# A change to a kernel

A Trainium2 kernel in raw Bass. Each change is traced through the code before it is run; then its result is given, and at the end why.

## The inputs

From the reference program:

~~~python
D_MODEL = 1024
BATCH = 1
SEQ = 512
DEPTH = 2
GRID_W = 64
CTX_LEN = 256
QBLK = 128
ROPE_THETA = 10000.0
EPS = 1e-6
POOL_GROUPS = 4
POOL_CH = 64
POOL_DIM = POOL_GROUPS * POOL_CH
POOL_WINDOWS = (2, 4, 8, 16)
HEAD_DIM = 64
GQA_HEADS = 12
GQA_KV_HEADS = 4
GQA_GROUP = GQA_HEADS // GQA_KV_HEADS
GQA_Q_DIM = GQA_HEADS * HEAD_DIM
GQA_KV_DIM = GQA_KV_HEADS * HEAD_DIM
L0_IN = POOL_DIM + GQA_Q_DIM + 2 * GQA_KV_DIM
L0_MIX = POOL_DIM + GQA_Q_DIM
MLA_HEADS = 8
MLA_NOPE = 64
MLA_ROPE = 32
MLA_QK = MLA_NOPE + MLA_ROPE
MLA_V = 64
MLA_Q_LORA = 384
MLA_KV_LORA = 256
NA_HEADS = 8
NA_HEAD_DIM = 64
NA_DIM = NA_HEADS * NA_HEAD_DIM
NA_ROWS = 8
NA_COLS = 16
L1_IN = MLA_Q_LORA + MLA_KV_LORA + MLA_ROPE + 3 * NA_DIM
L1_MIX = MLA_HEADS * MLA_V + NA_DIM
FFN_DIM = -(-8 * D_MODEL // (3 * 256)) * 256
DEPTH_2 = 1
N_HEADS = D_MODEL // HEAD_DIM
N_MOBA = N_HEADS // 4
N_FOX = (N_HEADS - N_MOBA) // 2
N_DIL = N_HEADS - N_MOBA - N_FOX
N_ALIBI = N_MOBA + N_DIL
def setup_inputs(seed=0):
    out = dict(first_inputs(seed))
    for name, value in second_inputs(seed + 1).items():
        if name != "x":
            out[name + "_2"] = value
    return out
def setup_inputs(seed=0):
    import zlib
    import numpy as np
    out = dict(_drawn_inputs(seed))
    spreads = {}
    factors = {'l0_norm_mix': 3.039,
     'l0_pool_scale': 3.076,
     'l0_q_gain': 8.0,
     'l0_k_gain': 8.0,
     'l1_norm_mix': 6.691,
     'l1_mla_q_a_gain': 8.0,
     'l1_mla_kv_a_gain': 4.081,
     'l1_mla_q_gain': 8.0,
     'l1_mla_k_gain': 8.0,
     'l1_na_q_gain': 8.0,
     'l1_na_k_gain': 8.0,
     'l1_na_rpb': 8.0,
     'attn_norm_2': 2.983,
     'q_gain_2': 6.324,
     'k_gain_2': 6.273,
     'out_gain_2': 37.494,
     'mlp_norm_2': 10.606}
    for name, (base, spread) in spreads.items():
        noise = np.random.default_rng([zlib.crc32(name.encode()), seed]).standard_normal(out[name].shape)
        drawn = base * np.exp(spread * noise) if base else spread * noise
        out[name] = jnp.asarray(drawn.astype(out[name].dtype))
    for name, factor in factors.items():
        out[name] = (out[name] * factor).astype(out[name].dtype)
    return out
~~~

## The kernel

This version passes the check below. Parts that the changes do not touch are left out, as marked.

~~~python
from contextlib import ExitStack
import numpy as np
import concourse.bass as bass
from concourse import mybir
ALU = mybir.AluOpType
ACT = mybir.ActivationFunctionType
F32 = mybir.dt.float32
F32R = mybir.dt.float32r
AX_X = mybir.AxisListType.X
P = 128
D = 1024
KD = D // P
TX, TC = 512, 256
T = TX + TC
# ... lines 15 to 29 left out
RING = 4
X_ONLY = ((0, TX),)
X_CTX = ((0, TX), (TX, TC))
def shape_tables():
# ... lines 34 to 62 left out
    for g, w in enumerate(POOL_W):
        for lo_t, n in ((0, TX), (TX, TC)):
            t = np.arange(n)
            cnt = np.clip(t - w // 2 + w, 0, n) - np.clip(t - w // 2, 0, n)
# ... lines 67 to 88 left out
FFN_CHUNKS = split_width(FFN // P, 8)
FFN_CHUNKS0 = [(0, 2)] + [(2 + f0, nf) for f0, nf in split_width(FFN // P - 2, 4)]
SLOTS = {0: 4, 1: 4}
LOW_WORDS = T + 2 * TX + 2 * T + 5 * T
LOW_AT = (4096, 5632, 4864, 6400, 0, 1792, 2560, 3328)
FF2_CHUNKS = split_width(FF2 // P, 8)
def build(nc, A, out):
    with ExitStack() as ctx:
# ... lines 97 to 106 left out
        raw = sb("raw", [P, RING, KD, P])
# ... lines 108 to 118 left out
        low_plain = nc.alloc_sbuf_tensor_at("low_plain", [P, LOW_WORDS], F32, offset=at_low)
# ... lines 120 to 145 left out
        def part(base, at, *dims):
            n = int(np.prod(dims))
            v = base[:, at:at + n]
            if len(dims) == 1:
                return v
            return v.rearrange("p (a b) -> p a b", a=dims[0])
# ... lines 152 to 233 left out
        landed = [sem(f"landed{i}") for i in range(RING)]
        raw_free = [sem(f"raw_free{i}") for i in range(RING)]
# ... lines 236 to 240 left out
        plan = {}
        cnt = {"r": 0, "u": 0, "g": 0, "a": 0, "p": 0, "pair": 0, "w4": None}
# ... lines 243 to 249 left out
        ring_total = []
        unit_ring = []
        def use_ring(n_dmas=1):
            r = cnt["r"]
            cnt["r"] += 1
            before = ring_total[r - RING] if r >= RING else 0
            ring_total.append(before + 16 * n_dmas)
            return r
        def plan_unit(key, split=True, n_dmas=1, r=None):
            if r is None:
                r = use_ring(n_dmas)
            u = None
            if split:
                u = cnt["u"]
                cnt["u"] += 1
                unit_ring.append(r)
            plan[key] = (u, r, cnt["g"])
            cnt["g"] += 1
        def plan_aux(key, group=None):
            if group is None:
                group = cnt["g"]
                cnt["g"] += 1
            plan[key] = (cnt["a"], group)
# ... lines 273 to 283 stand in the diff
            plan_aux(("xin", m))
        for i in (1, 2):
            for q in range(4):
                plan["ada", 0, i, q] = (None, None, cnt["g"])
            cnt["g"] += 1
            if i == 1:
# ... lines 290 to 299 left out
        def plan_hosted_norm(n):
            early, late = HOSTED[n]
# ... lines 302 to 310 left out
        def plan_inputs(st, units, vts, sums, two=(), ada=(), deferred=None, rings=()):
            seq = []
            open_group = None
            early = None
            for n in range(len(units) + 2):
                if n < len(units):
                    plan_unit((st, "U", n), True, 2 if n in two else 1, rings[n] if n < len(rings) else early)
                    early = None
# ... lines 319 to 329 left out
                elif n < len(ada) and ada[n]:
                    early = use_ring(2 if n + 1 in two else 1)
# ... lines 332 to 347 left out
        at = 0
        for name, n in (("c", 8), ("c_ctx", 8), ("an2", 8), ("mn2", 8), ("pscale", 2), ("qa", 3), ("kva", 2),
                        ("og2", 8), ("q2", 8), ("k2", 8), ("q0", 1), ("k0", 1), ("nq", 1), ("nk", 1),
# ... lines 351 to 359 left out
        for i in range(2):
            S0[i] = item(i, k0T[:, i], vc("k0"), T, blk64, rope=True)
        for t, n in enumerate(L0_Q):
            a = 6 * (t // 3) + t % 3
            L0_COLS[n] = [(256 + HD * a, HD), (256 + HD * (a + 3), HD)]
            S0[n] = item(2 + t, q0T[:, t], vc("q0"), T, blk64, rope=True)
# ... lines 366 to 374 stand in the diff
        plan_aux(("pool", 0))
        plan_aux(("pool", 1))
        def plan_square(key, ada=()):
            early = None
            n_dmas = 5 if key == ("wout", 0) else 1
            for m in range(KD):
                plan_unit(key + (m,), n_dmas=n_dmas, r=early)
                early = None
# ... lines 383 to 389 stand in the diff
        def plan_section(l, c, first, tiles):
            sec = dict(l=l, c=c, first=first, pairs=tiles // 2, p0=cnt["p"], pair0=cnt["pair"], u=cnt["u"],
                       base=2 * wslot(cnt["u"]), g=cnt["g"], sets=[], tiles=CHUNKS[l][c][0],
                       opening=not any(("sec", l, i) in plan for i in range(c)))
            for i in range(sec["pairs"]):
                for kind in ("gate", "up"):
                    sec["sets"].append(dict(kind=kind, p=cnt["p"], pair=cnt["pair"], tile=first + 2 * i,
                                            before=cnt["w4"], r=(use_ring(), use_ring())))
                    cnt["w4"] = sec["sets"][-1]["r"][0]
                    cnt["p"] += 1
                cnt["pair"] += 1
            if SLOTS[l] == 4 and 7 * len(sec["sets"]) % 4:
                flips.append(cnt["u"])
# ... lines 403 to 415 left out
        FAST = (0, 1)
        CHUNKS = {0: FFN_CHUNKS0 if 0 in FAST else FFN_CHUNKS, 1: FFN_CHUNKS}
# ... lines 418 to 593 left out
        PA1 = take_plain(Pairs("att1", latent_units(), 4, 1, 1, T, X_ONLY))
# ... lines 595 to 599 left out
        for n in range(PA3.n + 9):
# ... lines 601 to 614 left out
            if 3 <= n < PA3.n + 3:
                PA3.take(("pv", n - 3))
        PH = {}
        def stage_sems(st, *names):
            for n in names:
                PH[st, n] = sem(f"{st}_{n}")
        stage_sems("set", "means", "inv", "xact", "gain", "rest", "xnorm", "cload", "ones", "staged", "cond", "tables", "zero", "rows", "cols", "xload", "padrow", "pad", "poolw", "poolz",
                   "silu", "b", "icnt", "band", "steps", "mats", "cszero", "mod", "halves", "tri")
        stage_sems("staged", *[f"{i}{q}" for i in (1, 2, 3) for q in range(4)])
        stage_sems("in0", "pooling", "pooled", "pooly", "pooldone")
        stage_sems("in1", "kr")
        stage_sems("in2", "fg", "cum", "evac", "gate")
        stage_sems("norm5", "inv")
        stage_sems("latent", "hi", "lo")
# ... lines 629 to 634 stand in the diff
            for i, name in enumerate(names):
                s = sem(name)
                total = 0
                for st, counts in stages:
                    PH[st, name.split("_")[-1]] = s
                    BASE[st, name.split("_")[-1]] = total
                    total += counts[i]
        def input_counts(sums, vts):
            n = len(sums)
            stops = sum(1 for it in sums.values() if it["stop"])
            ropes = sum(1 for it in sums.values() if it["rope"])
# ... lines 646 to 649 left out
        shared_sems(("pair_scores", "pair_max", "pair_prob", "pair_turned", "pair_pta", "pair_ptd", "pair_pv", "pair_ofree",
                     "pair_rs", "pair_rst", "pair_rsm", "pair_rb", "pair_nrm", "pair_hi", "pair_lo"),
                    [(C.st, (C.n, 2 * C.n, 2 * C.n, len(C.by), C.n_act, C.n_dve, C.n, len(C.use), C.tiles, C.tiles, C.tiles)
                      + (C.tiles * len(C.spread),) * 2 + n_split) for C, n_split in ((PA0, (12, 12)), (PA1, (0, 0)), (PA2, (4, 4)), (PA3, (8, 8)))])
        stage_sems("att3", "slope", "foxtab", "cumrow", "foxrow", "rowfree", "square", "added", "gsum", "gcopy", "gstd",
                   "gdiag", "gspread", "scaled", "gated", "slopetab")
        shared_sems(("res_x", "res_sq", "res_ssq"), [("res0", (4, 0, 0))] + [(f"res{i}", (KD,) * 3) for i in range(1, 6)])
        shared_sems(("norm_std", "norm_diag", "norm_tmp", "norm_hi", "norm_h"), [(f"norm{i}", (1, 1, KD, KD, KD)) for i in range(6)])
        shared_sems(("ffn_act", "ffn_prod", "ffn_hi", "ffn_lo"),
                    [(f"ffn{i}", ((2 if i in FAST else n // P),) * 2 + (n // P,) * 2)
                     for i, n in enumerate((FFN, FFN, FF2))])
        stage_sems("fast", "sum", "hi", "lop", "lod", "done", "copy", "out", "silu", "hid", "full", "tsum", "thi", "tlo")
        flat_scr = scr[:].rearrange("p a b -> p (a b)")
        W1, W2, W4 = (part(flat_scr, 3072 + 512 * i, 4, P) for i in range(3))
# ... lines 664 to 669 stand in the diff
            if s >= 4:
                return part(low, LOW_AT[7] + (0 if w is whi else 3 * 512) + 512 * (s - 4), 4, P)
            return w[:, s // 2, 4 * (s % 2):4 * (s % 2) + 4, :]
        def slot_of(sec, i):
            i -= 7 * sec["p0"]
            if SLOTS[sec["l"]] == 7:
                return i % 7 if i % 7 >= 4 else (sec["base"] + i % 7) % 4
            return (sec["base"] + i) % 4
        def blocks(st):
            r1, r2 = (raw[:, r % RING] for r in st["r"])
# ... lines 680 to 704 left out
        def t_sum(l, a, half):
            return low_pair(low_plain, half, *T_AT[a]) if l == 0 else full_pair(1, half, *T_AT[a])
# ... lines 707 to 709 left out
            hi, lo, k = T_ROWS[a]
            k += 2 * half
            return hi[:, k:k + 2, TX:T], lo[:, k:k + 2, TX:T]
        def t_piece(l, a, j):
            return tuple(v[:, j % 2] for v in t_pieces(l, a, j // 2))
        def when(what, count):
# ... lines 716 to 721 stand in the diff
                return raw_free[r % RING], r // RING + 1
            return unit_done, u + 1 + 4 * j
        def auxiliary(key):
            return aux_done, plan[key][0] + 1
        def group_of(key):
            return plan[key][-1]
# ... lines 728 to 731 left out
        def ps(key, n=T, rows=P):
# ... lines 733 to 735 left out
        def _(sp):
# ... lines 737 to 740 left out
            def load_ada(l, i, q):
                w = A[f"l{l}_ada_w"].rearrange("(k p) n -> p k n", p=P)
                r = plan["ada", l, i, q][1]
                if r >= RING:
                    sp.wait_ge(raw_free[r % RING], r // RING)
                sp.dma_start(raw[:, r % RING].rearrange("p (a b) c -> p a (b c)", a=2),
                             w[:, 2 * q:2 * q + 2, 512 * i:512 * i + 512]).then_inc(landed[r % RING], 16)
            with nc.allow_non_contiguous_dma(reason="small vectors"):
# ... lines 749 to 751 left out
                sp.dma_start(ident, A["mats"][:, 0]).then_inc(PH["set", "cond"], 16)
                sp.wait_ge(*when(("set", "zero"), 1))
                for key, src in (("c", two("c", P)), ("c_ctx", rows_of("c_ctx"))):
                    sp.dma_start(vrow[VC[key]:VC[key] + KD, 1, :], src).then_inc(PH["set", "cond"], 16)
                for q in range(RING):
                    load_ada(0, 0, q)
                sp.dma_start(ones_d, A["mats"][:, 1]).then_inc(PH["set", "ones"], 16)
# ... lines 759 to 761 left out
                for name in ("l0_ada_b", "l0_norm_mix", "l0_norm_ffn", "l1_ada_b", "l1_norm_mix", "l1_norm_ffn"):
                    n = A[name].shape[0] // P
                    sp.dma_start(vrow[at:at + n, 0, :], rows_of(name)).then_inc(PH["set", "rows"], 16)
                    at += n
                for key, src in (("an2", two("attn_norm_2", P)),
# ... lines 767 to 772 left out
                    sp.dma_start(vrow[VC[key]:VC[key] + n, 1, :], src).then_inc(PH["set", "rows"], 16)
                for key, name in (("q0", "l0_q_gain"), ("k0", "l0_k_gain"), ("nq", "l1_na_q_gain"), ("nk", "l1_na_k_gain")):
                    for i in range(2):
                        sp.dma_start(vrow[VC[key]:VC[key] + 1, 1, HD * i:HD * i + HD],
                                     A[name].rearrange("(a p) -> a p", a=1)).then_inc(PH["set", "rows"], 16)
                for key, name in (("mq", "l1_mla_q_gain"), ("mk", "l1_mla_k_gain")):
                    sp.dma_start(vrow[VC[key]:VC[key] + 1, 1, 0:HD],
                                 A[name].rearrange("(a p) -> a p", a=1)[:, 0:HD]).then_inc(PH["set", "rows"], 16)
                for q in range(4):
                    load_staged(2, q)
            def columns(name):
                return A[name].rearrange("(k p) n -> p k n", p=P)
            def load(r, blocks, j=0, rows=KD):
                if r >= RING:
                    sp.wait_ge(raw_free[r % RING], r // RING + j)
                at = 0
                for src, width in blocks:
                    ins = sp.dma_start(raw[:, r % RING, 0:rows, at:at + width], src)
                    ins.then_inc(landed[r % RING], 16)
# ... lines 792 to 798 stand in the diff
                    if n == 0 or n > len(ada_groups) or ada_groups[n - 1] in (None, LAST_GAIN):
                        load(plan[st, "U", n][1], [(w[:, :, c:c + m], m) for c, m in cols[n]])
                    if n < len(hosted):
                        ada(*hosted[n])
                    if st == "in0" and n == 1:
                        for q in range(4):
                            load_staged(3, q)
                        sp.dma_start(mats[:, 2:6], A["mats"][:, 2:6]).then_inc(PH["set", "mats"], 16)
                    if n < len(ada_groups) and ada_groups[n] not in (None, LAST_GAIN):
                        load(plan[st, "U", n + 1][1], [(w[:, :, c:c + m], m) for c, m in cols[n + 1]])
                        ada(*ada_groups[n])
            def square_with_ada(key, w, rows, ada_groups):
                def tile(m):
                    if key == ("wout", 0):
                        paired_rows(m)
# ... lines 814 to 822 stand in the diff
                r = plan["wout", 0, m][1]
                cols = slice(P * m, P * m + P)
                heads = A["l0_w_out"][POOL_ROWS:, :].rearrange("(g h j p) n -> h p g j n", g=2, h=2, j=3)
                if r >= RING:
                    sp.wait_ge(raw_free[r % RING], r // RING)
                sp.dma_start(raw[:, r % RING, 0:2, :], columns("l0_w_out")[:, 0:2, cols]).then_inc(landed[r % RING], 16)
                for h in range(2):
                    for g in range(2):
                        sp.dma_start(raw[HD * h:HD * h + HD, r % RING, 2 + 3 * g:5 + 3 * g, :],
                                     heads[h][:, g, :, cols]).then_inc(landed[r % RING], 16)
            def relative_rows(t):
                with nc.allow_non_contiguous_dma(reason="small table"):
                    for head in (2 * t, 2 * t + 1):
                        for r in range(TX // GRID):
                            src = bass.AP(pad_dram.tensor, (head * 15 + 7 - r) * 47, [[1, 16], [47, 8], [1, 32]])
                            sp.dma_start(rpb_rows[16 * r:16 * r + 16, head % 4].rearrange("p (a b) -> p a b", a=8),
# ... lines 839 to 864 left out
            def ffn(l, ups, down, chunks):
                for c, (f0, nf) in enumerate(chunks):
                    per = 4 // len(ups)
                    hosted = HOSTED[1 + 2 * l] if c == 0 and l < 2 else ()
                    done = 1 if hosted else 0
# ... lines 870 to 875 left out
                    r0 = plan["up", l, c, 4 * done][1]
                    with sp.Fori(0, nf // per - done) as j:
                        for b in range(4):
                            w = ups[b % len(ups)]
                            m = f0 + per * done + b // len(ups)
                            load(r0 + b, [(w[:, :, bass.ds((j * per + m) * P, P)], P)], j)
                    if l == 0 and c == len(chunks) - 1:
                        square_with_ada(("down", l, c), down[:, f0:f0 + nf], nf, ADA_DOWN0)
                        continue
                    r0 = plan["down", l, c, 0][1]
                    with sp.Fori(0, 2) as j:
                        for b in range(4):
                            load(r0 + b, [(down[:, f0:f0 + nf, bass.ds((j * 4 + b) * P, P)], P)], j, rows=nf)
# ... lines 889 to 894 stand in the diff
            inputs("in1", "l1_w_in", L1_COLS, hosted=HOSTED[2])
            for i, (w, width) in enumerate(((wq[:, 0], 768), (wq[:, 1], 768), (wq[:, 2], 768), (wkv[:, 0], 1024))):
                r = LATW[i]
# ... lines 898 to 908 stand in the diff
            square_matrix("w_out_2", 2)
            up2 = A["w_up_2"].rearrange("a (k p) n -> p (a k) n", p=P)
            down2 = A["w_down_2"].rearrange("a (k p) n -> p (a k) n", p=P)
            ffn(2, [up2], down2, FF2_CHUNKS)
            for t in range(4):
                sp.wait_ge(*when(("fin", "copy"), t + 1))
                sp.dma_start(out[0, P * t:P * t + P, :], ostage[:, t, :]).then_inc(PH["fin", "out"], 16)
            sp.wait_ge(*when(("fin", "out"), 64))
        @block.gpsimd
        def _(pool):
# ... lines 919 to 923 left out
            with nc.allow_non_contiguous_dma(reason="small table"):
                pool.dma_start(zrow[0:NAH * 15, :], A["l1_na_rpb"].rearrange("h r c -> (h r) c")).then_inc(PH["set", "padrow"], 16)
# ... lines 926 to 930 left out
            def lower(u, j=0):
                r = unit_ring[u]
                kh = half_tiles(u)
                for half, k in enumerate((0, kh)):
# ... lines 935 to 937 left out
                    ins.then_inc(raw_free[r % RING] if half else lo_half, 1)
# ... lines 939 to 947 left out
            def fast_lowers(sec):
                for st in sec["sets"]:
                    p = st["p"]
                    a11, a12, a21, a22 = blocks(st)
                    for q, src in ((0, a11), (1, a12), (6, a22)):
                        s = slot_of(sec, 7 * p + q)
                        pool.wait_ge(PH["fast", "hi"], 7 * p + q + 1)
                        if q == 6:
                            pool.wait_ge(PH["fast", "lod"], 3 * p + 3)
                        ins = pool.tensor_tensor(half_slot(wlo, s), src, half_slot(whi, s).bitcast(F32), ALU.subtract)
                        if q == 6:
                            ins.then_inc(raw_free[st["r"][1] % RING], 1)
                        else:
                            ins.then_inc(PH["fast", "lop"], 1)
# ... lines 962 to 985 left out
            def local_tables():
                for t in range(4):
                    for h in range(2):
                        slot = (2 * t + h) % 4
                        if t < 2:
                            if h == 0:
                                pool.wait_ge(*when(("att1", "scores"), 4 * (t + 1)))
# ... lines 993 to 1121 left out
        def _(act):
            n_split = cnt["u"]
            def upper(u, j=0):
                r = unit_ring[u]
                act.wait_ge(landed[r % RING], ring_total[r] + 16 * j)
# ... lines 1127 to 1135 left out
            def fast_upper(sec, i):
# ... lines 1137 to 1139 left out
                if q == 0:
                    r = st["r"][0]
                    act.wait_ge(landed[r % RING], ring_total[r])
                elif 2 <= q <= 5:
                    act.wait_ge(PH["fast", "sum"], 4 * p + (2, 1, 3, 4)[q - 2])
                act.activation(half_slot(whi, slot_of(sec, i)), (a11, a12, W2, W1, a21, W4, a22)[q],
                               ACT.Copy).then_inc(PH["fast", "hi"], 1)
            def fast_next(sec, i):
# ... lines 1148 to 1150 left out
                elif i < end + 4:
                    u, half = sec["u"] + (i - end) // 2, (i - end) % 2
                    if half == 0:
                        r = unit_ring[u]
                        act.wait_ge(landed[r % RING], ring_total[r])
                    upper_half(u, half)
            def fast_section(sec):
                l, n = sec["l"], FAST_N[sec["l"]]
                h, s1, mid, sg, hid = fast_parts(n)
                done, out = PH["fast", "done"], PH["fast", "out"]
                def hidden_tiles(st, i):
                    act.wait_ge(PH["fast", "hid"], 2 * st["pair"] + 2)
# ... lines 1163 to 1166 left out
                for at, st in enumerate(sec["sets"]):
                    p = st["p"]
                    b1 = banks(sec, st)[0]
                    for q in range(7):
                        act.wait_ge(done, 7 * p + q + 1)
                        if q == 0:
# ... lines 1173 to 1176 left out
                            act.activation(s1, b1, ACT.Copy).then_inc(PH["fast", "copy"], 1)
                        fast_next(sec, 7 * p + q + SLOTS[l])
                        if st["kind"] == "up" and q == 0:
                            act.wait_ge(out, 4 * (p - 1) + 4)
                            act.activation(sg, sg, ACT.Silu).then_inc(PH["fast", "silu"], 1)
# ... lines 1182 to 1185 left out
            def fast_operands(l, half):
                for at, a in enumerate(T_ORDER):
                    act.wait_ge(PH["fast", "tsum"], T_BEFORE[l] + 4 * half + (4 if l == 0 else at + 1))
                    act.activation(t_pieces(l, a, half)[0], t_sum(l, a, half), ACT.Copy).then_inc(PH["fast", "thi"], 1)
            def fast_ffn(l, chunks, ranges, last_i):
# ... lines 1191 to 1194 left out
                for c, (f0, nf) in enumerate(chunks):
# ... lines 1196 to 1215 left out
                    for m in range(KD):
                        act.wait_ge(*product_of(("down", l, c, m)))
# ... lines 1218 to 1238 left out
            def ada(l, i):
                act.wait_ge(*product_of(("ada", l, i, 3)))
                turn = ADA_ORDER.index((l, i))
                if turn >= 2:
                    act.wait_ge(*auxiliary(("adaT",) + ADA_ORDER[turn - 2]))
# ... lines 1244 to 1257 left out
            def norm(i, ranges, shift, second=None):
# ... lines 1259 to 1271 left out
                for k in range(KD):
# ... lines 1273 to 1278 left out
                    if l in FAST:
                        ins.then_inc(PH["fast", "full"], 1)
                        act.wait_ge(PH["fast", "full"], T_BEFORE[l] + k + 1)
# ... lines 1282 to 1364 left out
            def turned_copy(C, n, g):
# ... lines 1366 to 1370 left out
                if n >= 2:
                    act.wait_ge(*when((C.st, "pv"), n - 1))
# ... lines 1373 to 1395 left out
            def latent_rows():
# ... lines 1397 to 1400 left out
                for n in range(LAT + 2):
                    key = ("lat", "rows", n)
                    latent = n < LAT_Q
                    if n < LAT:
                        act.wait_ge(*auxiliary(key))
                        for r in LATW[0:3] if n == LAT_Q - 1 else LATW[3:] if n == LAT - 1 else ():
                            act.sem_inc(raw_free[r % RING], 1)
# ... lines 1408 to 1441 left out
            def local_attention():
                C = PA2
                for n in range(C.n + 5):
                    turned_copy(C, n - 2, 0)
                    exponentials(C, n)
                    if n in LATENT_SPLIT:
                        t = LATENT_SPLIT[n]
                        act.wait_ge(*when(("att1", "nrm"), t + 1))
# ... lines 1450 to 1456 left out
            def causal_attention():
                C = PA3
                done = 0
                for n in range(C.n + 10):
# ... lines 1461 to 1481 left out
                    for gi in group_end(at) if at is not None else ():
                        a, b, w = GROUPS3[gi]
                        for m in range(a, b):
                            t = ORDER3[m]
                            if t in FOX_TILES:
                                act.wait_ge(*when(("att3", "gated"), FOX_TILES.index(t) + 1))
# ... lines 1488 to 1500 left out
            def ffn(l, chunks, ranges, last_i):
# ... lines 1502 to 1504 left out
                for c, (f0, nf) in enumerate(chunks):
                    key0 = ("up", l, c, 0)
                    u0 = plan[key0][0]
                    if c:
                        act.wait_ge(unit_done, plan["down", l, c - 1, KD - 1][0] + 1)
# ... lines 1510 to 1555 left out
                    for m in range(KD):
                        act.wait_ge(*product_of(("down", l, c, m)))
# ... lines 1558 to 1567 left out
            act.dma_start(xtok[:, 0:4, :], A["x"].rearrange("a (t p) d -> p (a t) d", p=P)).then_inc(PH["set", "xload"], 16)
            act.dma_start(xtok[:, 4:6, :], A["ctx"].rearrange("a (t p) d -> p (a t) d", p=P)).then_inc(PH["set", "cload"], 16)
# ... lines 1570 to 1596 left out
            act.dma_start(halves[0:12], A["mats"][0:12, 6]).then_inc(PH["set", "halves"], 16)
# ... lines 1598 to 1613 left out
            with nc.allow_non_contiguous_dma(reason="small vectors"):
                act.dma_start(rope[:], A["rope"][:, 0:2]).then_inc(PH["set", "tables"], 16)
                act.dma_start(dT, A["icnt"]).then_inc(PH["set", "icnt"], 16)
                act.dma_start(bfox[:], A["b_forget_2"].rearrange("a b -> b a")).then_inc(PH["set", "b"], 16)
                act.wait_ge(*when(("set", "poolz"), 1))
                for g in range(4):
                    o = HD * (g % 2)
                    act.dma_start(poolw[o:o + HD, g // 2, o:o + HD], A["l0_pool_w"][g]).then_inc(PH["set", "poolw"], 16)
# ... lines 1622 to 1639 left out
            act.dma_start(rope[:, 0, 0:256], A["tokrope"]).then_inc(PH["lat", "cos"], 16)
            for i, name in enumerate(("l1_mla_q_gain", "l1_mla_k_gain")):
                act.dma_start(rgain[i], bass.AP(A[name].tensor, HD, [[0, P], [1, MROPE]])).then_inc(PH["lat", "gain"], 16)
# ... lines 1643 to 1651 left out
            act.dma_start(namask, A["namask"].rearrange("p a b -> p (a b)")).then_inc(PH["att2", "mask"], 16)
# ... lines 1653 to 1657 left out
            act.dma_start(band12[:], A["band"][:, 1:3, 0:TX]).then_inc(PH["set", "band"], 16)
# ... lines 1659 to 1677 left out
            act.dma_start(band0, A["band"][:, 0, 0:TX]).then_inc(PH["set", "tri"], 16)
            act.dma_start(sel[0:N_FOX], A["sel"]).then_inc(PH["set", "tri"], 16)
            act.dma_start(tri, A["band"][:, 3, 3 * P:4 * P]).then_inc(PH["set", "tri"], 16)
# ... lines 1681 to 1684 left out
        def _(pe):
# ... lines 1686 to 1688 left out
            def unit(key, rhi, rlo, ranges, k_tiles=KD, j=0, h_ready=None, between={}, order=None):
# ... lines 1690 to 1694 left out
                for at, k in enumerate(order):
                    if max(order[0:at + 1]) >= half_tiles(u) and (at == 0 or max(order[0:at]) < half_tiles(u)):
                        pe.wait_ge(raw_free[r % RING], r // RING + 1 + j)
# ... lines 1698 to 1708 left out
            def first_units(keys, ranges_of, h_ready, rhs=(hhi, hlo), order=range(KD), after=0, between={}):
# ... lines 1710 to 1715 left out
                for at, i in steps:
                    k, (u, _, g) = order[at], plan[keys[i]]
                    if at == 0 and max(order[0:KD // 2]) >= 4 or at == 4:
                        pe.wait_ge(raw_free[plan[keys[i]][1] % RING], plan[keys[i]][1] // RING + 1)
# ... lines 1720 to 1724 left out
                        pe.matmul(o, wlo[:, wslot(u), k], rhs[0][:, k, t0:t0 + w], start=False, stop=False)
                        mm = pe.matmul(o, whi[:, wslot(u), k], rhs[0][:, k, t0:t0 + w], start=False, stop=at == KD - 1)
                    if at == KD - 1:
                        mm.then_inc(unit_done, 1)
                    if i == len(keys) - 1 and at in between:
                        between[at]()
# ... lines 1731 to 1745 stand in the diff
                for q in range(4):
                    pe.wait_ge(PH["staged", f"{i}{q}"], 16)
                    for k in range(2):
                        cg = 2 * (q % 2) + k
                        mm = pe.matmul(G[g % 4][32 * cg:32 * cg + 32, 0:512], cs[:, 2 * q + k, :], staged(i, q)[:, k],
                                       start=q < 2, stop=q >= 2)
                mm.then_inc(PH["set", "staged"], 1)
            def ada_turn(l, i):
                a, g = plan["adaT", l, i]
                turn = ADA_ORDER.index((l, i))
# ... lines 1756 to 1761 left out
            def latent_rows():
                for r in LATW:
                    pe.wait_ge(landed[r % RING], ring_total[r])
# ... lines 1765 to 1831 left out
            def inputs(st, sums, vts, rhs, n_units, ranges_of, h_ready=None, deferred=None):
                vs = sorted(vts)
                for op, n in plan[st, "seq"]:
# ... lines 1835 to 1838 left out
                    if op == "U":
# ... lines 1840 to 1842 left out
                        elif n == 0:
                            late = {0: lambda: ada_staged(3), 1: lambda: ada_turn(*LAST_GAIN)} if st == "in0" else {}
# ... lines 1845 to 1916 left out
            def pair_values(C, m):
# ... lines 1918 to 1930 left out
                mm.then_inc(PH[C.st, "pv"], 1)
# ... lines 1932 to 2019 left out
            def fast_section(sec):
                n = FAST_N[sec["l"]]
                h = n // 2
                done, out = PH["fast", "done"], PH["fast", "out"]
# ... lines 2024 to 2028 left out
                for at, st in enumerate(sec["sets"]):
# ... lines 2030 to 2032 left out
                    for q in range(7):
                        s = slot_of(sec, 7 * p + q)
                        if 2 <= q <= 4:
                            pe.wait_ge(PH["fast", "lod"], 3 * p + q - 1)
                        elif q >= 5:
                            r = st["r"][q - 5]
                            pe.wait_ge(raw_free[r % RING], r // RING + 1)
                        else:
                            pe.wait_ge(PH["fast", "lop"], 2 * p + q + 1)
                        if at == 0 and q in (0, 1, 3, 5):
                            take_group(sec["g"] + (q + 1) // 2)
                        elif q == 0 and at >= 2:
                            pe.wait_ge(PH["fast", "copy"], p - 1)
                        elif at and q in (1, 3, 5):
                            pe.wait_ge(out, 4 * (p - 1) + {1: 1, 3: 3, 5: 4}[q])
                        for j in range(4):
                            if at == 0 and sec["opening"] and q == 2 and j % 2 == 0:
                                pe.wait_ge(PH["fast", "tlo"], T_BEFORE[sec["l"]] + 2 * j + 4)
# ... lines 2051 to 2054 left out
                        mm.then_inc(done, 1)
            def fast_ffn(l, chunks, ranges, h_ready):
                for c, (f0, nf) in enumerate(chunks):
# ... lines 2058 to 2063 left out
                    if sets_of(l, c):
                        fast_section(plan["sec", l, c])
                        p = sets_of(l, c)[-1]["p"]
                        pe.wait_ge(PH["fast", "copy"], p + 1)
                    down_pair(l, c, nf, f0, ranges, p)
                    groups = ADA_DOWN0 if l == 0 and c == len(chunks) - 1 else ()
                    for b in range(1, KD):
                        if b > 1:
                            if p is not None and b < 4:
                                pe.wait_ge(PH["fast", "out"], 4 * p + b + 1)
                            unit(("down", l, c, b), ahi, alo, ranges, k_tiles=nf)
# ... lines 2075 to 2078 left out
            def down_pair(l, c, nf, f0, ranges, p):
                for ks in (range(max(nf - 2, 1)), range(max(nf - 2, 1), nf)):
                    for b in range(2):
                        u, r, g = plan["down", l, c, b]
                        for k in ks:
                            if k == 0:
                                pe.wait_ge(lo_half, u + 1)
                                if p is not None and b:
                                    pe.wait_ge(PH["fast", "out"], 4 * p + 1)
                                take_group(g)
                            if k == half_tiles(u):
                                pe.wait_ge(raw_free[r % RING], r // RING + 1)
# ... lines 2091 to 2099 left out
            def ffn(l, chunks, ranges, h_ready):
                per = 4 if l == 2 else 2
                tiles = 0
                for c, (f0, nf) in enumerate(chunks):
# ... lines 2104 to 2114 left out
                    done = 1 if c == 0 else 0
# ... lines 2116 to 2124 left out
                        unit(("down", l, c, b), ahi, alo, ranges, k_tiles=nf, h_ready=first if b == 0 else None)
                    for b in range(4, 8):
                        unit(("down", l, c, b), ahi, alo, ranges, k_tiles=nf)
# ... lines 2128 to 2192 left out
            pe.wait_ge(*when(("att1", "ofree"), len(PA1.use)))
# ... lines 2194 to 2221 left out
        def _(dve):
# ... lines 2223 to 2256 left out
            def norm(i, ranges, gain, shift):
# ... lines 2258 to 2272 left out
                for k in range(KD + 1):
                    if k < KD:
                        if k >= 2:
                            dve.wait_ge(*when((f"norm{i}", "h"), k - 1))
                        if k >= 2 and l in FAST:
                            dve.wait_ge(PH["fast", "full"], T_BEFORE[l] + k - 1)
# ... lines 2279 to 2311 left out
            def inputs(st, sums, vts, n_units, vdst, extra=None, ada_groups=(), evacuate={}):
                vs = sorted(vts)
                done = rotated = 0
                for n in range(1, n_units + 2):
# ... lines 2316 to 2323 left out
                    if n - 1 in sums and sums[n - 1]["stop"]:
                        it, key = sums[n - 1], (st, "S", n - 1)
                        w = it["n"]
                        dve.wait_ge(*when((st, "std"), done + 1))
# ... lines 2328 to 2383 left out
            def pair_copies(C, n):
                if 0 <= n < C.n and len(C.groups[n]) > 1:
# ... lines 2386 to 2388 left out
                    if n >= 2:
                        dve.wait_ge(*when((C.st, "pv"), n - 1))
# ... lines 2391 to 2393 left out
                if 0 <= m < C.n:
                    dve.wait_ge(*when((C.st, "pv"), m + 1))
                    dve.tensor_copy(C.units[m]["out"], C.bank(("pv", m))[:, 0:P]).then_inc(PH[C.st, "ofree"], 1)
# ... lines 2397 to 2473 left out
            def plain_output(C, t, out_at, o, sums):
                dve.wait_ge(*when((C.st, "rb"), t + 1))
                dve.wait_ge(*when((C.st, "ofree"), C.use["pv", 4 * t + 3] + 1))
# ... lines 2477 to 2504 left out
            def causal_attention():
                C = PA3
                slopes = 0
                for n in range(C.n + 10):
                    if n < C.n and n % 4 == 0:
                        at = n // 4
                        t = ORDER3[at]
                        if t in FOX_TILES:
                            dve.wait_ge(*when(("att3", "foxtab"), 2 * FOX_TILES.index(t) + 2))
# ... lines 2514 to 2528 left out
                    if at is not None:
                        dve.wait_ge(*when(("att3", "rb"), at + 1))
                        dve.wait_ge(*when(("att3", "ofree"), C.use["pv", 4 * at + 3] + 1))
# ... lines 2532 to 2612 left out
            def fast_sum(st, which):
                p = st["p"]
                a11, a12, a21, a22 = blocks(st)
                done = PH["fast", "sum"]
                if which == 0:
                    if p:
                        dve.wait_ge(PH["fast", "lod"], 3 * p - 1)
                    r = st["r"][1]
                    dve.wait_ge(landed[r % RING], ring_total[r])
# ... lines 2622 to 2667 left out
            def fast_section(sec):
                l, n = sec["l"], FAST_N[sec["l"]]
                h, s1, mid, sg, hid = fast_parts(n)
                done, out, mult = PH["fast", "done"], PH["fast", "out"], PH["fast", "hid"]
# ... lines 2672 to 2731 left out
                    dve.tensor_tensor(lo, t_sum(l, a, half), hi.bitcast(F32), ALU.subtract).then_inc(PH["fast", "tlo"], 1)
# ... lines 2733 to 2763 left out
                        residual_tiles(lambda m: ("down", l, c, m), last_i, ranges, gate, ADA_DOWN0 if l == 0 else ())
# ... lines 2765 to 2821 left out
                        residual_tiles(lambda m: ("down", l, c, m), last_i, ranges, gate, ADA_DOWN0 if l == 0 else ())
# ... lines 2823 to 2974 left out
    return sum(1 for it in sums.values() if it["stop"] and it["s"] < s)
def exact_before(sums, s):
    return sum(1 for it in sums.values() if it["exact"] and it["s"] < s)
# ... lines 2978 to 3001 left out
~~~

## The check

Each version is built for the chip and then run in the instruction-level simulator with its race detector on. The run must end, and the outputs must be finite and agree with the reference within bounds. A version can fail by a data race, a semaphore race, a deadlock, NaN or inf, wrong values, a read of memory that it has not written, or a refusal by the build. The simulator fills memory that was never written with NaN and refuses most reads of bytes that still belong to an earlier tile.

## Change 1, to the kernel above

~~~diff
--- before.py
+++ after.py
@@ -273,11 +273,17 @@
             cnt["a"] += 1
             return group
         def plan_ada(l, i):
+            if (l, i) in STAGED:
+                for q in range(4):
+                    plan["ada", l, i, q] = (None, None, cnt["g"])
+                cnt["g"] += 1
+                return
             for q in range(4):
                 plan_unit(("ada", l, i, q), split=False)
                 if q:
                     cnt["g"] -= 1
                     plan["ada", l, i, q] = plan["ada", l, i, q][:2] + (cnt["g"] - 1,)
+        STAGED = [(1, 9), (1, 5), (1, 11)]
         plan_aux("cond")
         plan_ada(0, 0)
         for m in range(4):
@@ -366,9 +372,9 @@
         LAST_GAIN = (0, 3)
         ADA_IN0 = [LAST_GAIN, None] + [(0, 4 + i) for i in range(6)]
         ADA_WOUT0 = [(1, i) for i in (0, 1, 2, 3, 6, 7, 8)]
-        ADA_DOWN0 = [None, (1, 9)]
+        ADA_DOWN0 = [None] * 4 + [(1, 9)]
         HOSTED = {1: ((0, 10), (0, 11)), 2: ((1, 4), (1, 5)), 3: ((1, 10), (1, 11))}
-        ADA_ORDER = [(0, i) for i in range(10)] + ADA_WOUT0 + list(HOSTED[1]) + ADA_DOWN0[1:]
+        ADA_ORDER = [(0, i) for i in range(10)] + ADA_WOUT0 + list(HOSTED[1]) + ADA_DOWN0[4:]
         ADA_ORDER += list(HOSTED[2]) + list(HOSTED[3])
         plan_inputs("in0", L0_COLS, L0_V, S0, two=L0_Q, ada=ADA_IN0)
         IN0_END = cnt["g"]
@@ -383,7 +389,8 @@
                 if 0 < m <= len(ada) and ada[m - 1]:
                     plan_aux(("adaT",) + ada[m - 1])
                 if m < len(ada) and ada[m]:
-                    early = use_ring(n_dmas)
+                    if ada[m] not in STAGED:
+                        early = use_ring(n_dmas)
                     plan_ada(*ada[m])
         def plan_wout(l):
             plan_square(("wout", l), ADA_WOUT0 if l == 0 else ())
@@ -629,6 +636,7 @@
         stage_sems("in1", "sqlo")
         stage_sems("lat", "wkv", "cos", "gain", "table", "krsq", "step", "square", "ss", "std", "tok", "vcopy")
         stage_sems("att2", "rpb0", "rpb1", "mask", "table")
+        stage_sems("late", "q0", "q1", "q2", "q3", "done")
         stage_sems("fin", "x", "copy", "out")
         BASE = {}
         def shared_sems(names, stages):
@@ -664,6 +672,8 @@
         def fast_parts(n):
             h = n // 2
             return h, flat_scr[:, 0:h], part(flat_scr, 2304, 2, h), part(flat_scr, 4608, 4, h), part(flat_scr, 768, 4, h)
+        def late_block(q):
+            return part(low_plain, 3328 + 1024 * q if q < 3 else 1792, 2, 512)
         def sets_of(l, c):
             return plan["sec", l, c]["sets"] if ("sec", l, c) in plan else []
         def half_slot(w, s):
@@ -716,6 +726,8 @@
             return PH[what], count + BASE.get(what, 0)
         def product_of(key, j=0):
             u, r, _ = plan[key]
+            if key[0] == "ada" and key[1:3] in STAGED:
+                return PH["late", "done"], STAGED.index(key[1:3]) + 1
             if r is None:
                 return PH["set", "staged"], key[2]
             if u is None:
@@ -792,7 +804,18 @@
                     at += width
             def ada(l, i):
                 for q in range(4):
-                    load_ada(l, i, q)
+                    if (l, i) not in STAGED:
+                        load_ada(l, i, q)
+            def load_late(at, blocks):
+                l, i = STAGED[at]
+                w = A[f"l{l}_ada_w"].rearrange("(k p) n -> p k n", p=P)
+                if at == 0:
+                    sp.wait_ge(PH["fast", "done"], 7 * sum(len(sets_of(0, c)) for c in range(len(CHUNKS[0]))))
+                else:
+                    sp.wait_ge(*when(("late", "done"), at))
+                for q in blocks:
+                    sp.dma_start(late_block(q),
+                                 w[:, 2 * q:2 * q + 2, 512 * i:512 * i + 512]).then_inc(PH["late", f"q{q}"], 16)
             def inputs(st, name, cols, ada_groups=(), hosted=()):
                 w = columns(name) if len(A[name].shape) == 2 else A[name].rearrange("a (k p) n -> p (a k) n", p=P)
                 for n in range(len(cols)):
@@ -814,9 +837,11 @@
                         return
                     load(plan[key + (m,)][1], [(w[:, :, P * m:P * m + P], P)], rows=rows)
                 for m in range(KD):
-                    if not (0 < m <= len(ada_groups) and ada_groups[m - 1]):
+                    if not (0 < m <= len(ada_groups) and ada_groups[m - 1] and ada_groups[m - 1] not in STAGED):
                         tile(m)
-                    if m < len(ada_groups) and ada_groups[m]:
+                    if key[0] == "down" and m == 3:
+                        load_late(0, range(4))
+                    if m < len(ada_groups) and ada_groups[m] and ada_groups[m] not in STAGED:
                         tile(m + 1)
                         ada(*ada_groups[m])
             def paired_rows(m):
@@ -889,6 +914,7 @@
             inputs("in0", "l0_w_in", L0_COLS, ADA_IN0)
             square_with_ada(("wout", 0), columns("l0_w_out"), KD, ADA_WOUT0)
             fast_ffn(0, [columns("l0_ffn_w_gate"), columns("l0_ffn_w_up")], columns("l0_ffn_w_down"), CHUNKS[0])
+            load_late(1, range(4))
             wq, wkv = columns("l1_mla_w_uq"), columns("l1_mla_w_ukv")
             sp.wait_ge(*when(("in0", "rotated"), 8))
             sp.dma_start(wkv1, wkv[:, 1, :]).then_inc(PH["lat", "wkv"], 16)
@@ -898,11 +924,14 @@
                 sp.wait_ge(raw_free[r % RING], r // RING)
                 sp.dma_start(raw[:, r % RING].rearrange("p a b -> p (a b)")[:, 0:width],
                              w).then_inc(landed[r % RING], 16)
+            load_late(2, range(3))
             relative_rows(0)
             relative_rows(1)
             for t in (2, 3):
                 sp.wait_ge(*when(("att2", "table"), 2 * (t - 1)))
                 relative_rows(t)
+            sp.wait_ge(*when(("att1", "pv"), PA1.n))
+            load_late(2, range(3, 4))
             square_matrix("l1_w_out", 1)
             fast_ffn(1, [columns("l1_ffn_w_gate"), columns("l1_ffn_w_up")], columns("l1_ffn_w_down"), CHUNKS[1])
             inputs("in2", "w_in_2", B2_COLS)
@@ -1731,15 +1760,23 @@
             def ada(l, i):
                 g = plan["ada", l, i, 0][2]
                 take_group(g)
+                at = STAGED.index((l, i)) if (l, i) in STAGED else None
                 for q in range(4):
-                    r = plan["ada", l, i, q][1]
-                    pe.wait_ge(landed[r % RING], ring_total[r])
-                    w = raw[:, r % RING].rearrange("p (a b) c -> p a (b c)", a=2)
+                    if at is not None:
+                        pe.wait_ge(PH["late", f"q{q}"], 16 * (at + 1))
+                        w = late_block(q)
+                    else:
+                        r = plan["ada", l, i, q][1]
+                        pe.wait_ge(landed[r % RING], ring_total[r])
+                        w = raw[:, r % RING].rearrange("p (a b) c -> p a (b c)", a=2)
                     for k in range(2):
                         cg = 2 * (q % 2) + k
                         mm = pe.matmul(G[g % 4][32 * cg:32 * cg + 32, 0:512], cs[:, 2 * q + k, :], w[:, k],
                                        start=q < 2, stop=q >= 2)
-                    mm.then_inc(raw_free[r % RING], 1)
+                    if at is None:
+                        mm.then_inc(raw_free[r % RING], 1)
+                    elif q == 3:
+                        mm.then_inc(PH["late", "done"], 1)
             def ada_staged(i):
                 g = plan["ada", 0, i, 0][2]
                 take_group(g)
~~~

### Trace

1. Hunks, in order.
 - `plan_ada` plans members of `STAGED = [(1, 9), (1, 5), (1, 11)]` with no ring and no unit, one PSUM group each.
 - `ADA_DOWN0` moves (1, 9) from index 1 to index 4; `ADA_ORDER` slices from 4.
 - `plan_square` skips the early ring for a staged block.
 - Five semaphores are added: `late_q0`..`late_q3` and `late_done`.
 - `late_block(q)` places four [P, 2, 512] blocks in `low_plain`.
 - `product_of` returns `late done` for staged blocks.
 - SP: `ada` skips staged blocks, and `load_late` is called at five places.
 - PE: `ada` reads `late_block` and increments `late done`.

2. Extents. `LOW_WORDS` = 768 + 1024 + 1536 + 3840 = 7168 words. Blocks q0, q1, q2 cover 3328..4352, 4352..5376 and 5376..6400; q3 covers 1792..2816. They are disjoint and inside the tensor. `part(low_plain, ..., 2, 512)` gives [P, 2, 512], the shape of `w[:, 2 * q:2 * q + 2, 512 * i:512 * i + 512]`. `low_plain` is F32. `w[:, k]` is a [128, 512] moving operand in SBUF, and its output is 512 fp32 columns, one 2 KiB bank. The operands are legal.

3. Does group numbering shift? The old `plan_ada` runs `plan_unit` four times and takes back 1 for q = 1, 2, 3, so it adds one group net. The staged branch also adds one. `(None, None, cnt["g"])` serves both `group_of` (last entry) and PE's `[2]`. `split=False` made no unit before, so `u`, `wslot` and `flips` do not move.

4. Does ring numbering break? The old block took four rings, one full turn of `RING = 4`, so removing it keeps slot parity, though plan and SP must also agree. In `plan_square` at m = 4, (1, 9) is staged, so `early` stays None and unit 5 takes its ring in order. SP at m = 4 does not load tile 5 early. At m = 5 the test reads `0 < 5 <= 5 and ada_groups[4] and ada_groups[4] not in STAGED`, which is false, so `not` calls `tile(5)`. For m = 1..4 the entry is None and the tile is loaded. Each tile goes out exactly once.

5. For hosted pairs, `inputs("in1")` with empty `ada_groups` loads every unit itself, and `ada(1, 5)` becomes empty. The planner for hosted blocks is left out. It reaches rings for the block only through `plan_ada`, as far as printed lines show.

6. Is the index into `late` consistent with PE order? `ADA_ORDER` ends (1, 9), (1, 4), (1, 5), (1, 10), (1, 11). The staged ones appear in `STAGED` order, so `late done` reaches 1, 2, 3 in that order, matching `STAGED.index(...) + 1`. The increment sits on the last matmul of q = 3. The Trainium skill's TensorE page states that matmuls complete in program order, so it covers the reads of q = 0..2.

7. Semaphore race on `q0`..`q3`? For at = 0, PE waits for 16. The next DMA on that semaphore follows `wait_ge(late done, 1)`, which follows PE's wait. For at = 1 the target is 32, for at = 2 it is 48, the latter's loads behind done >= 2. Only one DMA is in flight per semaphore, and the full 16 means all data landed, by the Trainium skill's DMA page. No foreign increment can meet a wait.

8. First load: is `low_plain` free? SP waits for `fast done` at 7 × all layer-0 sets. PE increments `done` once per product and seven times per set, so the value is that of the last product. Layer-0 T sums live in `low_plain`, read by ACT's `t_pieces` copy and DVE's `tensor_tensor(lo, t_sum(...), hi...)`, which increments `tlo`. Before its products PE waits at j = 0 and j = 2 for `tlo` at T_BEFORE + 4 and T_BEFORE + 8, so all eight subtractions precede `done`. Each subtraction needs its `hi`, hence ACT's copy also precedes. Slots s >= 4 at `LOW_AT[7]` need `SLOTS` 7; here both layers have 4. Closed by the `tlo` wait.

9. Deadlock at that wait? SP has already issued every section's loads and down tiles 0..3. The last section needs none of tiles 4..7. PE's (1, 9) stands after down unit 4, and SP issues tile 4 after `load_late(0)`, whose wait has then been met. `load_late(1)` comes after tiles 5..7 are issued and needs only (1, 9) to run. No cycle appears.

10. Second load: all four blocks while `in1` begins. Its wait covers PE's read of the first contents. Whoever next writes `low` in the input or latent stage must follow PE's (1, 5). That block is hosted beside the first units, and evacuations of later units wait on later PE products, which are behind (1, 5). The exact buffers of the layer-1 stage are left out, so this rests on PE order for anything produced by matmuls.

11. Third load: q0..q2 after done >= 2, and q3 after `when(("att1", "pv"), PA1.n)`. `pv` is incremented by PE on the last matmul of each unit, and `when` adds the base of the shared semaphore, so the value means the final att1 unit. Splitting q3 off fits 1792..2816 holding an att1 operand. Does SP stall a producer there? What follows in the queue is `l1_w_out` and later weights, needed after att1; the `relative_rows` DMAs for att2 are already ahead of the wait. The cost is only prefetch. Whether 3328..6400 is idle through att1 and att2 cannot be read, since the placement lines are omitted.

12. Consumers: ACT waits on `product_of(("ada", l, i, 3))`, whose staged test precedes the `r is None` test. `(0, 1)` and `(0, 2)` are not in `STAGED` and keep `set staged`. `plan_aux(adaT)` for (1, 9) now falls at m = 5, still inside KD = 8. PE's loop over `b` reaches 4 and 5. Its four lines handling `groups` are omitted, but they take the list as data.

13. Weighing. Every count closes: rings, groups, `done` and the q totals. The riskiest access is the third load into 3328..6400 during attention, followed by the second q3. No printed line shows another user of those words at that time. The first load is closed by `tlo` before `fast done`, and reuse by `late done`. The forecast is a pass, with leftover risk of a data race in unseen `low` users.

Verdict before the run: it passes the check (chance of passing: 68 in 100).

### Result

The version passed the check. It also gave the right result on a Trainium2 chip.

## Why change 1 passed

A near version failed with a data race:

~~~text
PsumBankConflict: PSUM bank conflict (core 0): DVE READ(G3) and the earlier PE WRITE(G3) both use PSUM bank 6, partitions 0-31, and nothing orders them: the earlier instruction is PE instruction #6882 and engine DVE is only synchronized with PE instructions through #6872.
Prior Instruction I-15248 :  PE Matmult out=[dt.float32@G3_set:[[1024, 128], [1, 512]]] in=[dt.float32r@big_a_set+8704:[[12288, 128], [1, 512]], dt.float32r@whi_set+1408:[[2048, 128], [1, 128]]] start_tensor_calc=False stop_tensor_calc=False tile_size=(128, 128) tile_position=(0, 0) 
[cut]
~~~

From that version to this one:

~~~diff
--- before.py
+++ after.py
@@ -727,5 +727,5 @@
         def product_of(key, j=0):
             u, r, _ = plan[key]
-            if key[1:3] in STAGED:
+            if key[0] == "ada" and key[1:3] in STAGED:
                 return PH["late", "done"], STAGED.index(key[1:3]) + 1
             if r is None:
~~~

The easiest place to break is the new first test in `product_of`. The function serves every product key, not only modulation keys: `("down", l, c, m)` and `plan_square`'s `("wout", l, m)` reach it or have its shape. `key[1:3]` of `("wout", 1, 5)` is `(1, 5)`, which is in `STAGED` at index 1. m = 9 and m = 11 cannot occur, since KD is 8.

Without `key[0] == "ada"`, that consumer waits for `late done` >= 2. PE raises it in `ada(1, 5)`, long before `l1_w_out`. The reader then has no wait on its own product.

The near version shows this: DVE reads G3 while an earlier PE matmul into G3, bank 6, is unordered, with DVE synchronized only through #6872 against #6882. The writer uses `whi` weights with start and stop False, so it is mid-group. That the pair is `("wout", 1, 5)` is likely; the message names no key.

The guard sends that key back to `return unit_done, u + 1 + 4 * j`. The deciding rule is from the code: a wait must show that its own producer has completed, which `late done` >= 2 does not do for this product. The Trainium skill's PSUM page adds that two engines on one bank and quadrant collide. The near version on a chip: not run.

The trace in hindsight. The forecast was right, but no step tested the `key[0] == "ada"` guard. Step 12 came nearest: it checked only test order and the keys (0, 1) and (0, 2), and left out `("wout", 1, 5)`. Steps 6 to 9 closed the count, reuse and first-load questions soundly. Step 8 is loose in one place: the `tlo` waits do not stand before all products but at `q == 2` of the opening section's first set, after the products q = 0 and 1; the last `done` still follows them, so its conclusion holds.

Step 1 is false: "`load_late` is called at five places". The diff has four calls: (0, range(4)), (1, range(4)), (2, range(3)), (2, range(3, 4)).

Steps 5, 9, 10, 11 and 12 rested partly on left-out lines: the hosted planner, PE's `groups` handling, and the layer-1 users of `low`. For this program, the simulator pass settles the open doubt about those `low` words as far as its race detector sees; the chip run gave the right result.

To carry over. When a lookup shared by several key families gains a test on part of the key, run every family's keys through it: here a projection key's (layer, tile) equals a modulation key's (layer, index), and the consumer would wait on another producer's semaphore.
